# A change to a kernel

A Trainium2 kernel in raw Bass. Each change is traced through the code before it is run; then its result is given, and at the end why.

## The inputs

From the reference program:

~~~python
D_MODEL = 1024
BATCH = 1
SEQ = 1024
DEPTH = 2
GRID_W = 64
HEAD_DIM = D_MODEL // 16
GROUP_W = 4 * HEAD_DIM
MIX_WIDTH = 4 * GROUP_W
N_HEADS_A = 4
N_KV_A = 2
GQA_GROUP = N_HEADS_A // N_KV_A
N_HEADS_B = 4
MLA_Q_RANK = 3 * HEAD_DIM
MLA_KV_RANK = 2 * HEAD_DIM
MLA_NOPE = HEAD_DIM
MLA_ROPE = HEAD_DIM // 2
MLA_V = HEAD_DIM
N_HEADS_C = 4
DIFF_QK = HEAD_DIM // 2
DIFF_V = HEAD_DIM
N_HEADS_D = 4
NA_ROWS_MAX = 8
NA_COLS = 16
D_FF = 4 * D_MODEL
Q_BLOCK = 128
ROPE_BASE = 10000.0
EPS = 1e-6
A_COLS = (N_HEADS_A + 2 * N_KV_A) * HEAD_DIM
B_COLS = MLA_Q_RANK + MLA_KV_RANK + MLA_ROPE
C_COLS = 3 * GROUP_W
D_COLS = 3 * GROUP_W
IN_COLS = A_COLS + B_COLS + C_COLS + D_COLS
SPLITS = (A_COLS, A_COLS + B_COLS, A_COLS + B_COLS + C_COLS)
kernel_name = 'hybrid_parallel_heads_encoder'
_drawn_inputs = setup_inputs
def setup_inputs(seed: int = 0) -> dict:
    key = jax.random.key(seed)
    ks = jax.random.split(key, 26)
    L = DEPTH
    def dense(k, fan_in, fan_out):
        return jax.random.normal(k, (L, fan_in, fan_out), jnp.float32) * fan_in ** -0.5
    def gain(k, dim):
        return 1.0 + 0.02 * jax.random.normal(k, (L, dim), jnp.float32)
    def small(k, shape, sc):
        return sc * jax.random.normal(k, shape, jnp.float32)
    return {
        'x': jax.random.normal(ks[0], (BATCH, SEQ, D_MODEL), jnp.float32),
        'norm_mix_pre': gain(ks[1], D_MODEL),
        'norm_mix_post': gain(ks[2], D_MODEL),
        'norm_mlp_pre': gain(ks[3], D_MODEL),
        'norm_mlp_post': gain(ks[4], D_MODEL),
        'w_in': dense(ks[5], D_MODEL, IN_COLS),
        'a_q_norm': gain(ks[6], HEAD_DIM),
        'a_k_norm': gain(ks[7], HEAD_DIM),
        'b_cq_norm': gain(ks[8], MLA_Q_RANK),
        'b_ckv_norm': gain(ks[9], MLA_KV_RANK),
        'b_w_uq': dense(ks[10], MLA_Q_RANK, N_HEADS_B * (MLA_NOPE + MLA_ROPE)),
        'b_w_ukv': dense(ks[11], MLA_KV_RANK, N_HEADS_B * (MLA_NOPE + MLA_V)),
        'c_lambda_q1': small(ks[12], (L, DIFF_QK), 0.1),
        'c_lambda_k1': small(ks[13], (L, DIFF_QK), 0.1),
        'c_lambda_q2': small(ks[14], (L, DIFF_QK), 0.1),
        'c_lambda_k2': small(ks[15], (L, DIFF_QK), 0.1),
        'd_rel_bias': small(ks[16], (L, N_HEADS_D, 2 * NA_ROWS_MAX - 1, 2 * NA_COLS - 1), 0.1),
        'g_out_a': gain(ks[17], GROUP_W),
        'g_out_b': gain(ks[18], GROUP_W),
        'g_out_c': gain(ks[19], DIFF_V),
        'g_out_d': gain(ks[20], GROUP_W),
        'w_out': dense(ks[21], MIX_WIDTH, D_MODEL),
        'w_up': dense(ks[22], D_MODEL, D_FF),
        'w_down': dense(ks[23], D_FF, D_MODEL),
    }
def setup_inputs(seed=0):
    import zlib
    import numpy as np
    out = dict(_drawn_inputs(seed))
    spreads = {}
    factors = {'norm_mix_post': 2.98,
     'norm_mlp_pre': 3.546,
     'norm_mlp_post': 3.646,
     'a_q_norm': 7.639,
     'a_k_norm': 7.103,
     'b_cq_norm': 8.0,
     'b_ckv_norm': 3.879,
     'c_lambda_q2': 3.657,
     'c_lambda_k2': 2.975,
     'g_out_a': 5.992,
     'g_out_b': 6.314,
     'g_out_c': 8.0,
     'g_out_d': 6.119}
    for name, (base, spread) in spreads.items():
        noise = np.random.default_rng([zlib.crc32(name.encode()), seed]).standard_normal(out[name].shape)
        drawn = base * np.exp(spread * noise) if base else spread * noise
        out[name] = __import__('jax').numpy.asarray(drawn.astype(out[name].dtype))
    for name, factor in factors.items():
        out[name] = (out[name] * factor).astype(out[name].dtype)
    return out
~~~

## The kernel

This version passes the check below. Parts that the changes do not touch are left out, as marked.

~~~python
from contextlib import ExitStack
import math
import numpy as np
import concourse.bass as bass
from concourse import mybir
ALU = mybir.AluOpType
ACT = mybir.ActivationFunctionType
AX_X = mybir.AxisListType.X
F32 = mybir.dt.float32
F32R = mybir.dt.float32r
P = 128
SEQ, D, DEPTH = 1024, 1024, 2
NT = SEQ // P
KT = D // P
HALF = 512
HD = 64
GRID_W = 64
NHEAD = 4
B_Q, B_KV, B_ROPE = 3 * HD, 2 * HD, HD // 2
A0 = 0
# ... lines 21 to 25 left out
NA_R, NA_C = 8, 16
# ... lines 27 to 32 left out
REL_PAD = 64
REL_ROW = REL_N + 2 * REL_PAD
SKEW = 2 * GRID_W - 1
# ... lines 36 to 45 left out
    cb, sb = both(angles(t, B_ROPE))
# ... lines 47 to 79 left out
def build(nc, a, out):
    with ExitStack() as ctx:
        S = Sems(ctx, nc)
        x_copied = ctx.enter_context(nc.semaphore("x_copied"))
        skew_landed = ctx.enter_context(nc.semaphore("skew_landed"))
        def sb(c, name, shape, dt=F32):
            return c.enter_context(nc.sbuf_tensor(name, shape, dt))
# ... lines 87 to 93 left out
        h_hi = sb(ctx, "h_hi", [P, KT, SEQ], F32R)
        h_lo = sb(ctx, "h_lo", [P, KT, SEQ], F32R)
        eps_col = sb(ctx, "eps_col", [P, 1])
        rel_scratch = nc.dram_tensor("rel_scratch", (DEPTH, REL_ROW), F32).ap()
        skew = nc.dram_tensor("skew", (DEPTH, NHEAD * REL_R, GRID_W, SKEW), F32).ap()
# ... lines 99 to 135 left out
        HEAD = 2
# ... lines 137 to 141 left out
        def parts_done(units, n, rnd=None):
            count = sum(len(parts(units, u)) for u in range(n))
            return count if rnd is None else rnd * sum(len(parts(units, u)) for u in range(len(units))) + count
        def load_weights(sp, ring, units, rnd=None):
# ... lines 146 to 158 left out
        def landed(units, u, rnd=None):
            count = 16 * sum(len(units[v][0]) for v in range(u % 2, u + 1, 2))
            return count if rnd is None else rnd * (16 * sum(len(units[v][0]) for v in range(u % 2, len(units), 2))) + count
        def split_hi(act, ring, units, u, rnd=None):
            raw, hi, _ = ring
            if rnd is not None:
                act.wait_ge(S["gemm_done"], rnd * len(units) + (u + 1))
            elif u >= 2:
                act.wait_ge(S["gemm_done"], u - 1)
            part_list = parts(units, u)
            for j, part in enumerate(part_list):
                if j < len(part_list) - 1:
                    act.wait_ge(S["w_landed_head"], 16 if rnd is None else rnd * 16 + 16)
                else:
                    act.wait_ge(S[f"w_landed{u % 2}"], landed(units, u, rnd))
                for rows, cols in part:
                    last = nc.scalar.activation(hi[0:rows, u % 2, cols, :], raw[0:rows, u % 2, cols, :], ACT.Copy)
                last.then_inc(S["w_hi"], 1)
        def split_lo(pool, ring, units, u, rnd=None):
            raw, hi, lo = ring
            for j, part in enumerate(parts(units, u)):
                pool.wait_ge(S["w_hi"], parts_done(units, u, rnd) + (j + 1))
                for rows, cols in part:
                    last = nc.gpsimd.tensor_tensor(lo[0:rows, u % 2, cols, :], raw[0:rows, u % 2, cols, :],
                                                   hi[0:rows, u % 2, cols, :], ALU.subtract)
                last.then_inc(S["w_lo"], 1)
        def products(pe, dst, ring, units, u, x_hi, x_lo, rnd=None, before={}):
            _, hi, lo = ring
            rows_of = [rows for rows, cols in units[u][1] for _ in range(cols.start, cols.stop)]
            starts = [part[0][1].start for part in parts(units, u)]
            for k, rows in enumerate(rows_of):
                if k in starts:
                    pe.wait_ge(S["w_lo"], parts_done(units, u, rnd) + (starts.index(k) + 1 + (0 if rnd is None else 2)))
                if k in before:
                    before[k]()
                wh, wl = hi[0:rows, u % 2, k, :], lo[0:rows, u % 2, k, :]
                for n in range(2):
                    o = dst[:, n * HALF:(n + 1) * HALF]
                    tok = slice(n * HALF, (n + 1) * HALF)
                    nc.tensor.matmul(o, wh, x_hi[0:rows, k, tok], start=(k == 0), stop=False)
                    nc.tensor.matmul(o, wh, x_lo[0:rows, k, tok], start=False, stop=False)
                for n in range(2):
                    last = nc.tensor.matmul(dst[:, n * HALF:(n + 1) * HALF], wl,
                                            x_hi[0:rows, k, n * HALF:(n + 1) * HALF],
                                            start=False, stop=(k == len(rows_of) - 1))
            last.then_inc(S["gemm_done"], 1)
        FULL = [(P, slice(0, KT))]
        def full_unit(src):
            return ([(lambda w: w, src.rearrange("(k p) n -> p k n", p=P))], FULL)
        def transposes(pe, dst, src_of, n=8):
            for i in range(n):
                last = nc.tensor.transpose(dst[:, i * P:(i + 1) * P], src_of(i), ident[:, :])
            return last
        def row_vector(src):
            return src.partition_broadcast(P)
        def root(act, ss, width):
            return nc.scalar.activation(ss, ss, ACT.Sqrt, scale=1.0 / width, bias=eps_col[:, 0:1])
        def rstd(dve, ss, step):
            nc.vector.reciprocal(ss, ss).then_inc(S["dve_step"], 1)
            dve.wait_ge(S["dve_step"], step + 1)
            return step + 1
        def norm_stage(tag, ft, post_gain, pre_gain):
            post, pre = ft is not None, pre_gain is not None
            with ExitStack() as c, nc.Block() as block:
# ... lines 223 to 305 left out
                def _(dve):
                    step = 0
                    dve.wait_ge(S["gain_landed"], gains)
                    for t in range(NT + 2):
                        if post and t < NT:
                            dve.wait_ge(S["yroot_done"], t + 1)
                            step = rstd(dve, stat[:, 0, t:t + 1], step)
# ... lines 313 to 317 left out
                        if pre and 1 <= t <= NT:
                            s = t - 1
                            dve.wait_ge(S["root_done"], t)
                            step = rstd(dve, stat[:, 1, s:t], step)
                            if t >= 3:
                                dve.wait_ge(S["tr_done"], t - 2)
                            nc.vector.scalar_tensor_tensor(out=hn[:, s % 2, :], in0=x[:, s % 2, :],
                                                           scalar=stat[:, 1, s:t], in1=g_pre[:, :],
                                                           op0=ALU.mult, op1=ALU.mult).then_inc(S["norm_done"], 1)
                        if pre and t >= 2:
                            s = t - 2
                            dve.wait_ge(S["hi_done"], s + 1)
                            nc.vector.tensor_tensor(h_lo[:, :, s * P:(s + 1) * P],
                                                    h_ps[:, s % 2, :].rearrange("p (k n) -> p k n", k=KT),
                                                    h_hi[:, :, s * P:(s + 1) * P], ALU.subtract) \
                                .then_inc(S["lo_done"], 1)
            end_stage()
        def attention_stage(tag, maps, tiles, mix_cols, mix, combine=None):
# ... lines 336 to 347 left out
            with ExitStack() as c, nc.Block() as block:
# ... lines 349 to 357 left out
                t_ps = ps(c, f"t_ps_{tag}", [P, 2, HALF])
# ... lines 359 to 371 left out
                def _(pe):
                    def scores(n):
# ... lines 374 to 378 left out
                        for at in range(0, cnt * P, HALF):
                            w = min(HALF, cnt * P - at)
                            for j, (q, k) in enumerate(zip(q_of, k_of)):
                                last = nc.tensor.matmul(s_ps[:, n % 2, at:at + w], q(i),
                                                        k(first * P + at, first * P + at + w),
                                                        start=(j == 0), stop=(j == len(q_of) - 1))
                        last.then_inc(S["scores_done"], 1)
                    def turn(n):
                        m, i = seq(n)
                        pe.wait_ge(S["exp_done"], n + 1)
                        for p, k0, k1 in pieces(n):
                            if p >= 2:
                                pe.wait_ge(S["pt_lo"], p - 1)
                            transposes(pe, t_ps[:, p % 2, :],
                                       lambda k: prob[:, n % 2, (k0 + k) * P:(k0 + k + 1) * P], k1 - k0) \
                                .then_inc(S["ptr_done"], 1)
                    def values(g, half):
# ... lines 396 to 402 left out
                        for at in range(0, cut) if half == 0 else range(cut, len(steps)):
                            k, cols = steps[at]
                            for j, pt in enumerate((pt_h, pt_l)):
                                last = nc.tensor.matmul(ot_ps[:, cols], v[:, k, :],
# ... lines 407 to 409 left out
                        if half == 1:
                            last.then_inc(S["pv_done"], 1)
                    def finish(g):
# ... lines 413 to 416 left out
                        for j in range(2):
                            last = nc.tensor.matmul(o_ps[:, i + j, :], ot[:, g % 2, j * P:(j + 1) * P],
                                                    fold[:, :], start=True, stop=True)
                        last.then_inc(S["o_done"], 1)
                    scores(0)
                    scores(1)
                    for n in range(n_all + 3):
                        if n + 2 < n_all:
                            scores(n + 2)
                        if n < n_all:
                            turn(n)
# ... lines 428 to 432 left out
                def _(act):
                    def split(n):
# ... lines 435 to 439 left out
                        for p, k0, k1 in pieces(n):
                            act.wait_ge(S["ptr_done"], p + 1)
                            nc.scalar.activation(pt_h[:, g % 2, off + k0:off + k1, j * P:(j + 1) * P],
                                                 turned(p, k0, k1),
                                                 ACT.Copy).then_inc(S["pt_hi"], 1)
                    def lift(g):
# ... lines 446 to 448 left out
                        nc.scalar.activation(ot[:, g % 2, :], ot_ps[:, 0:2 * P], ACT.Copy) \
                            .then_inc(S["ot_done"], 1)
                    def exponential(n):
                        cnt = tiles[n % NT][1]
                        act.wait_ge(S["max_done"], n + 1)
                        if n >= 2:
                            act.wait_ge(S["ptr_done"], piece_end[n - 1])
                        nc.scalar.activation(prob[:, n % 2, 0:cnt * P], s_ps[:, n % 2, 0:cnt * P], ACT.Exp,
                                             scale=1.0 if tiles[n % NT][2] is None else -1.0, bias=nmax[:, n:n + 1], accum_out=z[:, n:n + 1]) \
# ... lines 458 to 467 left out
                def _(dve):
                    step = [0]
                    def after(ins):
                        step[0] += 1
                        ins.then_inc(S["dve_step"], 1)
                        dve.wait_ge(S["dve_step"], step[0])
                    def maximum(n):
# ... lines 475 to 478 left out
                        if bias is None:
                            nc.vector.tensor_reduce(nmax[:, n:n + 1], s, AX_X, ALU.max, negate=True) \
                                .then_inc(S["max_done"], 1)
                        else:
                            nc.vector.tensor_tensor_reduce(out=s, in0=s, in1=bias(m), scale=1.0,
                                                           scalar=MIN_START, op0=ALU.add, op1=ALU.min,
                                                           accum_out=nmax[:, n:n + 1]).then_inc(S["max_done"], 1)
                    def split(n):
                        m, i = seq(n)
                        g, j = n // 2, n % 2
                        off = tiles[i][0] - base_of[i // 2]
                        for p, k0, k1 in pieces(n):
                            dve.wait_ge(S["pt_hi"], p + 1)
                            at = (slice(None), g % 2, slice(off + k0, off + k1), slice(j * P, (j + 1) * P))
                            nc.vector.tensor_tensor(pt_l[at], turned(p, k0, k1), pt_h[at], ALU.subtract) \
                                .then_inc(S["pt_lo"], 1)
                    def divide(m):
                        zm = z[:, m * NT:(m + 1) * NT]
                        after(nc.vector.reciprocal(zm, zm))
                        dve.wait_ge(S["o_done"], (m + 1) * NT // 2)
                        zb = zm.unsqueeze(2).to_broadcast([P, NT, HD])
                        if combine is None:
                            nc.vector.tensor_tensor(mix[:, :, mix_cols(m)], o_ps[:, :, :], zb, ALU.mult) \
                                .then_inc(S["map_done"], 1)
                        else:
                            after(nc.vector.tensor_tensor(part[:, m % 2], o_ps[:, :, :], zb, ALU.mult))
                            if m % 2:
                                nc.vector.scalar_tensor_tensor(out=mix[:, :, mix_cols(m // 2)], in0=part[:, 1],
                                                               scalar=combine, in1=part[:, 0],
                                                               op0=ALU.mult, op1=ALU.add) \
                                    .then_inc(S["map_done"], 1)
                            else:
                                dve.sem_inc(S["map_done"], 1)
                    maximum(0)
                    maximum(1)
                    for n in range(n_all + 4):
                        if n + 2 < n_all:
                            maximum(n + 2)
                        if n < n_all:
                            split(n)
                        if n >= NT + 3 and (n - 3) % NT == 0:
                            divide((n - 3) // NT - 1)
            end_stage()
        def turn_values(pe, t_ps, u_sb, slot):
            return transposes(pe, t_ps[:, slot, :], lambda t: u_sb[:, slot, t * P:(t + 1) * P])
        with nc.Fori(0, DEPTH) as layer:
            def vec(name, lo=None, hi=None):
                v = a[name][bass.ds(layer, 1), :]
                return v if lo is None else v[:, lo:hi]
# ... lines 528 to 556 stand in the diff
                            for dst, name in ((cos, "cos_a"), (sin, "sin_a")):
                                sp.dma_start(dst[:, :, :], a[name].rearrange("(t p) d -> p t d", p=P)) \
                                    .then_inc(S["const_landed"], 16)
                            for h in range(3):
                                sp.dma_start(gain[:, h, :], row_vector(vec("a_k_norm" if h == 2 else "a_q_norm"))) \
# ... lines 562 to 600 stand in the diff
                            def after(ins):
# ... lines 602 to 660 stand in the diff
                    ckv_h = sb(cb, "ckv_h", [P, 1, SEQ], F32R)
                    ckv_l = sb(cb, "ckv_l", [P, 1, SEQ], F32R)
                    k_rope = sb(cb, "k_rope", [P, SEQ])
                    cs = sb(cb, "cos_sin", [P, SEQ])
                    R0, R1 = HD, HD + B_ROPE
                    with ExitStack() as c, nc.Block() as block:
                        ring = weight_ring(c, "b")
                        u_sb = sb(c, "b_u", [P, 3, SEQ])
                        sq = sb(c, "b_sq", [P, 3, SEQ])
                        r_sb = sb(c, "b_r", [P, 2, SEQ])
                        g_col = sb(c, "b_g", [P, 3])
                        rt = sb(c, "b_rt", [P, SEQ])
                        u_ps = ps(c, "b_u_ps", [P, 2, SEQ])
                        r_ps = ps(c, "b_r_ps", [P, 2, SEQ])
                        w = a["w_in"][layer]
                        def cols(c0, n):
                            return w[:, c0:c0 + n].rearrange("(k p) n -> p k n", p=P)
                        half = B_ROPE // 2
                        kr = B0 + B_Q + B_KV
                        units = [full_unit(w[:, B0:B0 + P]),
                                 ([(lambda w_: w_[:, :, 0:HD], cols(B0 + P, HD)),
                                   (lambda w_: w_[:, :, R0:R1], cols(kr, B_ROPE)),
                                   (lambda w_: w_[:, :, R1:R1 + half], cols(kr + half, half)),
                                   (lambda w_: w_[:, :, R1 + half:P], cols(kr, half))], FULL),
                                 full_unit(w[:, B0 + B_Q:B0 + B_Q + P])]
                        @block.sync
                        def _(sp):
                            load_weights(sp, ring, units)
                            sp.dma_start(cs[HD:P, :], a["cos_sin_b"]).then_inc(S["const_landed"], 16)
                            col = lambda v: v.rearrange("a p -> p a")
                            sp.dma_start(g_col[:, 0:1], col(vec("b_cq_norm", 0, P))).then_inc(S["const_landed"], 16)
                            sp.dma_start(g_col[0:HD, 1:2], col(vec("b_cq_norm", P, B_Q))).then_inc(S["const_landed"], 16)
                            sp.dma_start(g_col[:, 2:3], col(vec("b_ckv_norm"))).then_inc(S["const_landed"], 16)
                        @block.gpsimd
                        def _(pool):
                            for u in range(3):
                                split_lo(pool, ring, units, u)
                        @block.tensor
                        def _(pe):
                            def sums(r):
                                rows_of = (((0, P), (1, HD)), ((2, P),))[r]
                                pe.wait_ge(S["square_done"], 2 + r)
                                for n in range(2):
                                    for j, (u, rows) in enumerate(rows_of):
                                        last = nc.tensor.matmul(r_ps[:, r, n * HALF:(n + 1) * HALF], ones[0:rows, :],
                                                                sq[0:rows, u, n * HALF:(n + 1) * HALF],
                                                                start=(j == 0), stop=(j == len(rows_of) - 1))
                                last.then_inc(S["pe_step"], 1)
                            for u in range(3):
                                if u == 2:
                                    pe.wait_ge(S["gemm_out"], 1)
                                    pe.wait_ge(S["square_done"], 1)
                                products(pe, u_ps[:, u % 2, :], ring, units, u, h_hi, h_lo,
                                         before={KT // 2: lambda: sums(0)} if u == 2 else {})
                            sums(1)
                        @block.scalar
                        def _(act):
                            def unit_out(u):
                                act.wait_ge(S["gemm_done"], u + 1)
                                nc.scalar.activation(u_sb[:, u, :], u_ps[:, u % 2, :], ACT.Copy).then_inc(S["gemm_out"], 1)
                                nc.scalar.activation(sq[:, u, :], u_ps[:, u % 2, :], ACT.Square) \
                                    .then_inc(S["square_done"], 1)
                            def mean_root(r, width):
                                act.wait_ge(S["pe_step"], r + 1)
                                nc.scalar.activation(r_sb[:, r, :], r_ps[:, r, :], ACT.Sqrt, scale=1.0 / width,
                                                     bias=eps_col[:, 0:1]).then_inc(S["root_done"], 1)
                            def high(j, dst):
                                act.wait_ge(S["norm_done"], j + 1)
                                nc.scalar.activation(dst, u_sb[0:dst.shape[0], j, :], ACT.Copy).then_inc(S["hi_done"], 1)
                            split_hi(act, ring, units, 0)
                            split_hi(act, ring, units, 1)
                            unit_out(0)
                            split_hi(act, ring, units, 2)
                            unit_out(1)
                            mean_root(0, B_Q)
                            unit_out(2)
                            mean_root(1, B_KV)
# ... lines 738 to 741 left out
                        def _(dve):
                            step = 0
                            dve.wait_ge(S["const_landed"], 64)
                            dve.wait_ge(S["gemm_out"], 2)
                            nc.vector.tensor_tensor(k_rope[R0:R1, :], u_sb[R0:R1, 1, :], cs[R0:R1, :],
                                                    ALU.mult).then_inc(S["prep_done"], 1)
                            nc.vector.tensor_tensor(rt[R0:R1, :], u_sb[R1:P, 1, :], cs[R1:P, :],
                                                    ALU.mult).then_inc(S["prep_done"], 1)
                            dve.wait_ge(S["prep_done"], 2)
                            nc.vector.tensor_tensor(k_rope[R0:R1, :], k_rope[R0:R1, :], rt[R0:R1, :], ALU.add)
                            for r in range(2):
                                dve.wait_ge(S["root_done"], r + 1)
                                step = rstd(dve, r_sb[:, r, :], step)
                                for u, rows in (((0, P), (1, HD)) if r == 0 else ((2, P),)):
                                    nc.vector.scalar_tensor_tensor(out=u_sb[0:rows, u, :], in0=u_sb[0:rows, u, :],
                                                                   scalar=g_col[0:rows, u:u + 1], in1=r_sb[0:rows, r, :],
                                                                   op0=ALU.mult, op1=ALU.mult) \
                                        .then_inc(S["norm_done"], 1)
                            for j, (hi, lo) in enumerate(((cq_h[:, 0, :], cq_l[:, 0, :]),
                                                          (cq_h[0:HD, 1, :], cq_l[0:HD, 1, :]),
                                                          (ckv_h[:, 0, :], ckv_l[:, 0, :]))):
                                dve.wait_ge(S["hi_done"], j + 1)
                                nc.vector.tensor_tensor(lo, u_sb[0:hi.shape[0], j, :], hi, ALU.subtract)
                    end_stage()
                    with nc.Fori(0, NHEAD) as h, ExitStack() as ch:
                        q_h = sb(ch, "b_q_h", [P, SEQ], F32R)
                        q_l = sb(ch, "b_q_l", [P, SEQ], F32R)
                        k_h = sb(ch, "b_k_h", [P, SEQ], F32R)
                        k_l = sb(ch, "b_k_l", [P, SEQ], F32R)
                        v_s = sb(ch, "b_v_s", [P, NT, P], F32R)
                        QK = HD + B_ROPE
                        with ExitStack() as c, nc.Block() as block:
                            ring = weight_ring(c, "bh")
                            u_sb = sb(c, "bh_u", [P, 2, SEQ])
                            rt = sb(c, "bh_rt", [P, SEQ])
                            u_ps = ps(c, "bh_u_ps", [P, 2, SEQ])
                            t_ps = ps(c, "bh_t_ps", [P, 2, SEQ])
# ... lines 779 to 797 left out
                            def _(pe):
                                products(pe, u_ps[:, 0, :], ring, units, 0, cq_h, cq_l)
                                products(pe, u_ps[:, 1, :], ring, units, 1, ckv_h, ckv_l)
                                pe.wait_ge(S["gemm_out"], 2)
                                turn_values(pe, t_ps, u_sb, 1).then_inc(S["tt_done"], 1)
                            @block.scalar
                            def _(act):
# ... lines 805 to 807 left out
                                nc.scalar.activation(u_sb[:, 0, :], u_ps[:, 0, :], ACT.Copy, scale=QK ** -0.5) \
                                    .then_inc(S["gemm_out"], 1)
                                act.wait_ge(S["gemm_done"], 2)
                                nc.scalar.activation(u_sb[:, 1, :], u_ps[:, 1, :], ACT.Copy).then_inc(S["gemm_out"], 1)
                                nc.scalar.activation(k_h[0:HD, :], u_ps[0:HD, 1, :], ACT.Copy)
                                nc.scalar.activation(k_h[R0:R1, :], k_rope[R0:R1, :], ACT.Copy) \
                                    .then_inc(S["hi_done"], 1)
                                act.wait_ge(S["tt_done"], 1)
                                nc.scalar.activation(v_s[:, :, 0:HD],
                                                     t_ps[:, 1, :].rearrange("p (t d) -> p t d", t=NT)[:, :, HD:P],
                                                     ACT.Copy).then_inc(S["tt_hi"], 1)
                                act.wait_ge(S["prep_done"], 1)
                                nc.scalar.activation(q_h[0:QK, :], u_sb[0:QK, 0, :], ACT.Copy) \
                                    .then_inc(S["hi_done"], 1)
                            @block.vector
                            def _(dve):
                                dve.wait_ge(S["gemm_out"], 1)
                                nc.vector.tensor_tensor(rt[R0:R1, :], u_sb[R1:P, 0, :], cs[R1:P, :],
                                                        ALU.mult).then_inc(S["dve_step"], 1)
                                nc.vector.tensor_tensor(u_sb[R0:R1, 0, :], u_sb[R0:R1, 0, :], cs[R0:R1, :],
                                                        ALU.mult).then_inc(S["dve_step"], 1)
                                dve.wait_ge(S["dve_step"], 2)
                                nc.vector.tensor_tensor(u_sb[R0:R1, 0, :], u_sb[R0:R1, 0, :], rt[R0:R1, :],
                                                        ALU.add).then_inc(S["prep_done"], 1)
                                dve.wait_ge(S["hi_done"], 1)
                                nc.vector.tensor_tensor(k_l[0:HD, :], u_ps[0:HD, 1, :], k_h[0:HD, :], ALU.subtract)
                                nc.vector.tensor_tensor(k_l[R0:R1, :], k_rope[R0:R1, :], k_h[R0:R1, :], ALU.subtract)
                                dve.wait_ge(S["tt_hi"], 1)
# ... lines 836 to 838 left out
                                dve.wait_ge(S["hi_done"], 2)
# ... lines 840 to 847 left out
                def pair_stage(tag, c0, pair, scale, stack, v_s, extra_dma, extra_act, extra_dve):
                    with ExitStack() as c, nc.Block() as block:
# ... lines 850 to 852 left out
                        u_sb = sb(c, f"{tag}_u", [P, 1, SEQ])
                        u_ps = ps(c, f"{tag}_u_ps", [P, 3, SEQ])
                        t_ps = ps(c, f"{tag}_t_ps", [P, 1, SEQ])
# ... lines 856 to 858 left out
                        def _(sp):
# ... lines 860 to 862 left out
                            for j in range(2):
                                sp.wait_ge(S["hi_done"], j + 1)
                                sp.wait_ge(S["lo_done"], j + 1)
                                copies = stack(p_h[:, j], p_l[:, j], j == 1)
                                sent += len(copies)
                                for dst, src in copies:
                                    sp.dma_start(dst.bitcast(F32), src.bitcast(F32)).then_inc(S["stack_landed"], 16)
# ... lines 870 to 912 left out
                with ExitStack() as cc:
# ... lines 914 to 919 left out
                    with nc.Fori(0, 2) as pair, ExitStack() as ch:
                        qs = sb(ch, "c_q_s", [P, 4, SEQ], F32R)
                        ks = sb(ch, "c_k_s", [P, 4, SEQ], F32R)
                        v_s = sb(ch, "c_v_s", [P, NT, 2, P], F32R)
# ... lines 924 to 926 left out
                        def stack(hi, lo, is_k):
                            order = (hi, lo, hi, lo) if is_k else (hi, hi, lo, lo)
                            dst = ks if is_k else qs
# ... lines 930 to 944 left out
                        def lambda_sums(dve):
                            dve.wait_ge(S["gain_landed"], 80)
                            for j in range(2):
                                nc.vector.tensor_tensor_reduce(out=lj[:, :], in0=lv[:, 2 * j, :], in1=lv[:, 2 * j + 1, :],
                                                               scale=1.0, scalar=0.0, op0=ALU.mult, op1=ALU.add,
# ... lines 950 to 959 left out
                        maps = [([lambda i, m=m: qs[:, m, i * P:(i + 1) * P]],
# ... lines 961 to 963 left out
                        attention_stage("c", maps, tiles, lambda j: bass.ds(pair * P + (8 * HD + j * HD), HD),
                                        mix, combine=lam[:, 0:1])
                with nc.Fori(0, 2) as pair, ExitStack() as ch:
                    if True:
# ... lines 968 to 970 left out
                        v_s = sb(ch, "d_v_s", [P, NT, 2, P], F32R)
# ... lines 972 to 975 left out
                        def load_bias(sp):
# ... lines 977 to 980 left out
                            for r in range(2):
                                for h in range(2):
                                    row = layer * (NHEAD * REL_R) + pair * (2 * REL_R) + h * REL_R
                                    src = bass.AP(skew.tensor, row * (GRID_W * SKEW) + (GRID_W - 1),
# ... lines 985 to 1013 left out
                        maps = [([lambda i, h=h: qh[:, h, i * P:(i + 1) * P], lambda i, h=h: ql[:, h, i * P:(i + 1) * P]],
# ... lines 1015 to 1056 left out
                        def after(ins):
                            step[0] += 1
                            ins.then_inc(S["dve_step"], 1)
                            dve.wait_ge(S["dve_step"], step[0])
# ... lines 1061 to 1130 left out
                            nc.vector.tensor_copy(ft[:, u, :], u_ps[:, u % 2, :]).then_inc(S["gemm_out"], 1)
# ... lines 1132 to 1141 left out
                    u_ps = ps(c, "u_ps", [P, 2, SEQ])
# ... lines 1143 to 1235 left out
~~~

## The check

Each version is built for the chip and then run in the instruction-level simulator with its race detector on. The run must end, and the outputs must be finite and agree with the reference within bounds. A version can fail by a data race, a semaphore race, a deadlock, NaN or inf, wrong values, a read of memory that it has not written, or a refusal by the build. The simulator fills memory that was never written with NaN and refuses most reads of bytes that still belong to an earlier tile.

## Change 1, to the kernel above

~~~diff
--- before.py
+++ after.py
@@ -528,29 +528,37 @@
             norm_stage("mix_pre", None, None, vec("norm_mix_pre"))
             with ExitStack() as cm:
                 mix = sb(cm, "mix", [P, NT, D])
-                with nc.Fori(0, 2) as kv, ExitStack() as ca:
-                    q_h = sb(ca, "a_q_h", [P, 2, SEQ], F32R)
-                    q_l = sb(ca, "a_q_l", [P, 2, SEQ], F32R)
-                    k_s = sb(ca, "a_k_s", [P, SEQ], F32R)
-                    v_s = sb(ca, "a_v_s", [P, NT, P], F32R)
+                with ExitStack() as ca:
+                    q_h = sb(ca, "a_q_h", [P, 4, SEQ], F32R)
+                    q_l = sb(ca, "a_q_l", [P, 4, SEQ], F32R)
+                    k_s = sb(ca, "a_k_s", [P, 2, SEQ], F32R)
+                    v_s = sb(ca, "a_v_s", [P, 2, NT, P], F32R)
                     with ExitStack() as c, nc.Block() as block:
                         ring = weight_ring(c, "a")
                         u_sb = sb(c, "a_u", [P, 2, SEQ])
                         tok = sb(c, "a_tok", [P, NT, 3, HD])
                         sq = sb(c, "a_sq", [P, NT, 3, HD])
-                        rot = sb(c, "a_rot", [P, NT, 3, HD])
-                        dup = sb(c, "a_dup", [P, NT, 3, 2, HD])
-                        ss = sb(c, "a_ss", [P, NT * 3])
+                        rot = sq
+                        res = sb(c, "a_res", [P, NT, 3, HD])
+                        ss = sb(c, "a_ss", [P, 2, NT * 3])
                         gain = sb(c, "a_gain", [P, 3, HD])
                         cos = sb(c, "a_cos", [P, NT, HD])
                         sin = sb(c, "a_sin", [P, NT, HD])
                         u_ps = ps(c, "a_u_ps", [P, 2, SEQ])
                         t_ps = ps(c, "a_t_ps", [P, 2, SEQ])
                         w = a["w_in"][layer]
-                        units = [full_unit(w[:, bass.ds(kv * P + A0, P)]),
-                                 ([(lambda w_, j=j: w_[:, :, j * HD:(j + 1) * HD],
-                                    w[:, bass.ds(kv * HD + (A0 + (4 + 2 * j) * HD), HD)]
-                                    .rearrange("(k p) n -> p k n", p=P)) for j in range(2)], FULL)]
+                        units = []
+                        for kv in range(2):
+                            units.append(full_unit(w[:, A0 + kv * P:A0 + (kv + 1) * P]))
+                            units.append(([(lambda w_, j=j: w_[:, :, j * HD:(j + 1) * HD],
+                                            w[:, A0 + (4 + 2 * j + kv) * HD:A0 + (5 + 2 * j + kv) * HD]
+                                            .rearrange("(k p) n -> p k n", p=P)) for j in range(2)], FULL))
+                        back = [[t_ps[:, 0, :], t_ps[:, 1, :], u_ps[:, 0, :]],
+                                [u_ps[:, 0, :], u_ps[:, 1, :], t_ps[:, 0, :]]]
+                        def dst_h(kv, h):
+                            return q_h[:, 2 * kv + h, :] if h < 2 else k_s[:, kv, :]
+                        def v_part(t):
+                            return t.rearrange("p (t d) -> p t d", t=NT)
                         @block.sync
                         def _(sp):
                             load_weights(sp, ring, units)
@@ -562,39 +570,68 @@
                                     .then_inc(S["const_landed"], 16)
                         @block.gpsimd
                         def _(pool):
-                            for u in range(2):
+                            for u in range(4):
                                 split_lo(pool, ring, units, u)
                         @block.tensor
                         def _(pe):
-                            for u in range(2):
-                                products(pe, u_ps[:, u, :], ring, units, u, h_hi, h_lo)
-                            for u in range(2):
+                            def turn(u):
                                 pe.wait_ge(S["gemm_out"], u + 1)
-                                turn_values(pe, t_ps, u_sb, u).then_inc(S["tt_done"], 1)
-                            pe.wait_ge(S["prep_done"], 1)
-                            for h in range(3):
-                                dst = u_ps[:, h, :] if h < 2 else t_ps[:, 0, :]
-                                transposes(pe, dst, lambda t, h=h: dup[:, t, h].rearrange("p a d -> p (a d)")) \
-                                    .then_inc(S["ptr_done"], 1)
+                                if u >= 2:
+                                    pe.wait_ge(S["lo_done"], u - 1)
+                                turn_values(pe, t_ps, u_sb, u % 2).then_inc(S["tt_done"], 1)
+                            def turn_back(kv):
+                                pe.wait_ge(S["prep_done"], kv + 1)
+                                pe.wait_ge(S["gemm_out"], 3 + kv)
+                                if kv == 1:
+                                    pe.wait_ge(S["lo_done"], 3)
+                                for h in range(3):
+                                    transposes(pe, back[kv][h], lambda t: res[:, t, h, :].unsqueeze(1)
+                                               .to_broadcast([P, 2, HD])).then_inc(S["ptr_done"], 1)
+                            def product(u, before):
+                                if u >= 2:
+                                    pe.wait_ge(S["gemm_out"], u - 1)
+                                products(pe, u_ps[:, u % 2, :], ring, units, u, h_hi, h_lo, before=before)
+                            product(0, {})
+                            product(1, {HEAD: lambda: turn(0)})
+                            product(2, {HEAD: lambda: turn(1)})
+                            product(3, {KT - 1: lambda: turn_back(0)})
+                            turn(2)
+                            turn(3)
+                            turn_back(1)
                         @block.scalar
                         def _(act):
-                            for u in range(2):
-                                split_hi(act, ring, units, u)
-                            for u in range(2):
+                            def unit_out(u):
                                 act.wait_ge(S["gemm_done"], u + 1)
-                                nc.scalar.activation(u_sb[:, u, :], u_ps[:, u, :], ACT.Copy).then_inc(S["gemm_out"], 1)
-                            act.wait_ge(S["tt_done"], 2)
-                            nc.scalar.activation(v_s[:, :, 0:HD],
-                                                 t_ps[:, 1, :].rearrange("p (t d) -> p t d", t=NT)[:, :, HD:P],
-                                                 ACT.Copy).then_inc(S["tt_hi"], 1)
-                            act.wait_ge(S["dve_step"], 4)
-                            root(act, ss[:, :], HD).then_inc(S["root_done"], 1)
-                            for h in range(3):
-                                act.wait_ge(S["ptr_done"], h + 1)
-                                dst = q_h[:, h, :] if h < 2 else k_s[:, :]
-                                src = u_ps[:, h, :] if h < 2 else t_ps[:, 0, :]
-                                nc.scalar.activation(dst, src, ACT.Copy, scale=HD ** -0.5 if h < 2 else 1.0) \
-                                    .then_inc(S["hi_done"], 1)
+                                if u >= 2:
+                                    act.wait_ge(S["tt_done"], u - 1)
+                                nc.scalar.activation(u_sb[:, u % 2, :], u_ps[:, u % 2, :], ACT.Copy) \
+                                    .then_inc(S["gemm_out"], 1)
+                            def value_hi(kv):
+                                act.wait_ge(S["tt_done"], 2 * kv + 2)
+                                nc.scalar.activation(v_s[:, kv, :, 0:HD], v_part(t_ps[:, 1, :])[:, :, HD:P],
+                                                     ACT.Copy).then_inc(S["tt_hi"], 1)
+                            def mean_root(kv):
+                                act.wait_ge(S["square_done"], kv + 1)
+                                root(act, ss[:, kv, :], HD).then_inc(S["root_done"], 1)
+                            def back_hi(kv):
+                                for h in range(3):
+                                    act.wait_ge(S["ptr_done"], 3 * kv + h + 1)
+                                    nc.scalar.activation(dst_h(kv, h), back[kv][h], ACT.Copy,
+                                                         scale=HD ** -0.5 if h < 2 else 1.0).then_inc(S["hi_done"], 1)
+                            split_hi(act, ring, units, 0)
+                            split_hi(act, ring, units, 1)
+                            unit_out(0)
+                            split_hi(act, ring, units, 2)
+                            unit_out(1)
+                            split_hi(act, ring, units, 3)
+                            value_hi(0)
+                            mean_root(0)
+                            unit_out(2)
+                            back_hi(0)
+                            unit_out(3)
+                            value_hi(1)
+                            mean_root(1)
+                            back_hi(1)
                         @block.vector
                         def _(dve):
                             step = [0]
@@ -602,59 +639,58 @@
                                 step[0] += 1
                                 ins.then_inc(S["dve_step"], 1)
                                 dve.wait_ge(S["dve_step"], step[0])
-                            dve.wait_ge(S["tt_done"], 1)
-                            nc.vector.tensor_copy(tok[:, :, 0:2, :].rearrange("p t h d -> p t (h d)"),
-                                                  t_ps[:, 0, :].rearrange("p (t d) -> p t d", t=NT)) \
-                                .then_inc(S["dve_step"], 1)
-                            dve.wait_ge(S["tt_hi"], 1)
-                            nc.vector.tensor_copy(tok[:, :, 2, :],
-                                                  t_ps[:, 1, :].rearrange("p (t d) -> p t d", t=NT)[:, :, 0:HD]) \
-                                .then_inc(S["dve_step"], 1)
-                            nc.vector.tensor_tensor(v_s[:, :, HD:P],
-                                                    t_ps[:, 1, :].rearrange("p (t d) -> p t d", t=NT)[:, :, HD:P],
-                                                    v_s[:, :, 0:HD], ALU.subtract).then_inc(S["tt_lo"], 1)
-                            step[0] = 2
-                            dve.wait_ge(S["dve_step"], 2)
                             flat = tok[:, :, :, :].rearrange("p t h d -> p (t h) d")
-                            after(nc.vector.tensor_tensor(sq[:, :, :, :].rearrange("p t h d -> p (t h) d"),
-                                                          flat, flat, ALU.mult))
-                            after(nc.vector.tensor_reduce(ss[:, :], sq[:, :, :, :].rearrange("p t h d -> p (t h) d"),
-                                                          AX_X, ALU.add))
-                            dve.wait_ge(S["root_done"], 1)
-                            step[0] = rstd(dve, ss[:, :], step[0])
-                            after(nc.vector.tensor_tensor(flat, flat,
-                                                          ss[:, :].unsqueeze(2).to_broadcast([P, NT * 3, HD]), ALU.mult))
-                            dve.wait_ge(S["const_landed"], 80)
-                            gb = gain[:, :, :].rearrange("p h d -> p (h d)").unsqueeze(1).to_broadcast([P, NT, 3 * HD])
-                            after(nc.vector.tensor_tensor(tok[:, :, :, :].rearrange("p t h d -> p t (h d)"),
-                                                          tok[:, :, :, :].rearrange("p t h d -> p t (h d)"), gb, ALU.mult))
-                            q4 = HD // 4
-                            for d0 in range(0, HD, 2 * q4):
-                                for f, g in ((d0, d0 + q4), (d0 + q4, d0)):
-                                    nc.vector.tensor_tensor(
-                                        rot[:, :, :, f:f + q4], tok[:, :, :, g:g + q4],
-                                        sin[:, :, f:f + q4].unsqueeze(2).to_broadcast([P, NT, 3, q4]), ALU.mult) \
-                                        .then_inc(S["dve_step"], 1)
-                                    step[0] += 1
-                            dve.wait_ge(S["dve_step"], step[0])
-                            after(nc.vector.tensor_tensor(tok[:, :, :, :], tok[:, :, :, :],
-                                                          cos[:, :, :].unsqueeze(2).to_broadcast([P, NT, 3, HD]), ALU.mult))
-                            for j in range(2):
-                                last = nc.vector.tensor_tensor(
-                                    dup[:, :, :, j, :].rearrange("p t h d -> p (t h) d"), flat,
-                                    rot[:, :, :, :].rearrange("p t h d -> p (t h) d"), ALU.add)
-                                last.then_inc(S["prep_done" if j else "prep2_done"], 1)
-                            for h in range(2):
-                                dve.wait_ge(S["hi_done"], h + 1)
-                                nc.vector.scalar_tensor_tensor(out=q_l[:, h, :], in0=u_ps[:, h, :], scalar=HD ** -0.5,
-                                                               in1=q_h[:, h, :], op0=ALU.mult, op1=ALU.subtract)
-                            dve.wait_ge(S["hi_done"], 3)
-                            nc.vector.tensor_tensor(k_s[HD:P, :], t_ps[HD:P, 0, :], k_s[HD:P, :], ALU.subtract)
+                            by_token = tok[:, :, :, :].rearrange("p t h d -> p t (h d)")
+                            sq_flat = sq[:, :, :, :].rearrange("p t h d -> p (t h) d")
+                            for kv in range(2):
+                                dve.wait_ge(S["tt_done"], 2 * kv + 1)
+                                nc.vector.tensor_copy(tok[:, :, 0:2, :].rearrange("p t h d -> p t (h d)"),
+                                                      v_part(t_ps[:, 0, :])).then_inc(S["dve_step"], 1)
+                                dve.wait_ge(S["tt_hi"], kv + 1)
+                                nc.vector.tensor_copy(tok[:, :, 2, :], v_part(t_ps[:, 1, :])[:, :, 0:HD]) \
+                                    .then_inc(S["dve_step"], 1)
+                                nc.vector.tensor_tensor(v_s[:, kv, :, HD:P], v_part(t_ps[:, 1, :])[:, :, HD:P],
+                                                        v_s[:, kv, :, 0:HD], ALU.subtract)
+                                step[0] += 2
+                                dve.wait_ge(S["dve_step"], step[0])
+                                after(nc.vector.tensor_tensor(sq_flat, flat, flat, ALU.mult))
+                                nc.vector.tensor_reduce(ss[:, kv, :], sq_flat, AX_X, ALU.add).then_inc(S["square_done"], 1)
+                                dve.wait_ge(S["square_done"], kv + 1)
+                                dve.wait_ge(S["const_landed"], 80)
+                                gb = gain[:, :, :].rearrange("p h d -> p (h d)").unsqueeze(1).to_broadcast([P, NT, 3 * HD])
+                                after(nc.vector.tensor_tensor(by_token, by_token, gb, ALU.mult))
+                                dve.wait_ge(S["root_done"], kv + 1)
+                                step[0] = rstd(dve, ss[:, kv, :], step[0])
+                                after(nc.vector.tensor_tensor(flat, flat, ss[:, kv, :].unsqueeze(2)
+                                                              .to_broadcast([P, NT * 3, HD]), ALU.mult))
+                                q4 = HD // 4
+                                for d0 in range(0, HD, 2 * q4):
+                                    for f, g in ((d0, d0 + q4), (d0 + q4, d0)):
+                                        nc.vector.tensor_tensor(
+                                            rot[:, :, :, f:f + q4], tok[:, :, :, g:g + q4],
+                                            sin[:, :, f:f + q4].unsqueeze(2).to_broadcast([P, NT, 3, q4]), ALU.mult) \
+                                            .then_inc(S["dve_step"], 1)
+                                        step[0] += 1
+                                dve.wait_ge(S["dve_step"], step[0])
+                                after(nc.vector.tensor_tensor(tok[:, :, :, :], tok[:, :, :, :],
+                                                              cos[:, :, :].unsqueeze(2).to_broadcast([P, NT, 3, HD]), ALU.mult))
+                                if kv == 1:
+                                    dve.wait_ge(S["ptr_done"], 3)
+                                nc.vector.tensor_tensor(res[:, :, :, :].rearrange("p t h d -> p (t h) d"), flat,
+                                                        rot[:, :, :, :].rearrange("p t h d -> p (t h) d"),
+                                                        ALU.add).then_inc(S["prep_done"], 1)
+                                for h in range(2):
+                                    dve.wait_ge(S["hi_done"], 3 * kv + h + 1)
+                                    nc.vector.scalar_tensor_tensor(out=q_l[:, 2 * kv + h, :], in0=back[kv][h],
+                                                                   scalar=HD ** -0.5, in1=dst_h(kv, h), op0=ALU.mult,
+                                                                   op1=ALU.subtract).then_inc(S["lo_done"], 1)
+                                dve.wait_ge(S["hi_done"], 3 * kv + 3)
+                                nc.vector.tensor_tensor(k_s[HD:P, kv, :], back[kv][2][HD:P, :], k_s[HD:P, kv, :],
+                                                        ALU.subtract).then_inc(S["lo_done"], 1)
                     end_stage()
-                    maps = [([lambda i, h=h: q_h[:, h, i * P:(i + 1) * P], lambda i, h=h: q_l[:, h, i * P:(i + 1) * P]],
-                             [lambda x0, x1: k_s[:, x0:x1]] * 2, v_s) for h in range(2)]
-                    attention_stage("a", maps, [(0, NT, None)] * NT,
-                                    lambda m: bass.ds(kv * P + m * HD, HD), mix)
+                    maps = [([lambda i, m=m: q_h[:, m, i * P:(i + 1) * P], lambda i, m=m: q_l[:, m, i * P:(i + 1) * P]],
+                             [lambda x0, x1, m=m: k_s[:, m // 2, x0:x1]] * 2, v_s[:, m // 2]) for m in range(4)]
+                    attention_stage("a", maps, [(0, NT, None)] * NT, lambda m: slice(m * HD, (m + 1) * HD), mix)
                 with ExitStack() as cb:
                     cq_h = sb(cb, "cq_h", [P, 2, SEQ], F32R)
                     cq_l = sb(cb, "cq_l", [P, 2, SEQ], F32R)
~~~

### Trace

1. Hunks in order.
- Allocation: the `Fori` over `kv` goes. `q_h`, `q_l` become [P,4,SEQ], `k_s` [P,2,SEQ], `v_s` [P,2,NT,P]. `rot` aliases `sq`, `dup` becomes `res`, and `ss` gets a kv index.
- Units: four, with static columns. `back` names PSUM for the turned-back tiles.
- Pool: four `split_lo` calls.
- PE: `turn`, `turn_back`, `product`, using `before` hooks. Semaphores `gemm_out`, `lo_done`, `tt_done`, `prep_done`, `ptr_done`.
- ACT: new order of splits, `unit_out`, `value_hi`, `mean_root`, `back_hi`.
- DVE: loop over kv, gain before rstd, `square_done` and `lo_done` added, `tt_lo` and `prep2_done` removed.
- Attention: four maps in one call.

2. Space. PSUM: `u_ps` 8 KiB + `t_ps` 8 KiB = 16 KiB, unchanged. SBUF bytes per partition: h_hi+h_lo 65536, mix 32768, q 32768, k 8192, v 8192, ring 24576 (three tiles indexed [P,2,KT,P]; the allocation is left out), u_sb 8192, tok+sq+res 18432, ss 192, gain 768, cos+sin 4096, eps 4. Sum 203716. The Trainium skill (SBUF page) gives about 208 KiB = 212992 usable. The roughly 9 KB left hold `ident`, `ones`, `fold`: about 1.3 KB if they are [P,128], [P,128] and [P,64]. It fits. The attention stage holds 147460 plus about 43 KB for prob, pt_h, pt_l, ot. It fits.

3. Columns. kv=1, j=1: `A0 + (4+2+1)*HD`; before, `kv*HD + A0 + 6*HD`. Equal. The full unit is `A0 + kv*P`, equal. DMAs per slot: slot 0 units 0,2 give `landed` 16, 32; slot 1 units 1,3 give 32, 64. `load_weights` is partly left out; it serves three units in the b stage with the same helpers.

4. First trips. PE runs product(0), giving `gemm_done` 1. ACT, after splits 0 and 1, does unit_out(0): `gemm_out` 1. product(1) at k=2 calls turn(0), waiting `gemm_out` 1, which no later PE work gates. t_ps[0] is written: `tt_done` 1. product(2) waits `gemm_out` 1 before u_ps[0] is overwritten. split_hi(2) waits `gemm_done` 1, before unit_out(1). At k=2 turn(1) waits `gemm_out` 2: ACT needs `gemm_done` 2, already given. `tt_done` 2.

5. Middle. product(3) waits `gemm_out` 2, so u_ps[1] is free. split_hi(3) waits `gemm_done` 2. Can turn_back(0) at k=7 deadlock inside product(3)? It needs `prep_done` 1 and `gemm_out` 3. ACT after split_hi(3): value_hi(0) needs `tt_done` 2; mean_root(0) needs `square_done` 1; unit_out(2) needs `gemm_done` 3 and `tt_done` 1. DVE needs `tt_done` 1, `tt_hi` 1, constants 80 (2 tables + 3 gains = 5×16) and `root_done` 1. Nothing needs `gemm_done` 4. The loop is open.

6. What does turn_back(0) overwrite? t_ps[0]: read by the tok copy, whose `dve_step` was awaited. t_ps[1]: read by ACT (`tt_hi`) and by the v_s subtract, which lost its increment. Is that subtract ordered? `prep_done` 1 is attached to a later DVE instruction, and the Trainium skill (PSUM page) calls VectorE's queue strict FIFO. FIFO alone says nothing about data visibility, but between the subtract and the add stand `after(...)` waits, each on a later DVE instruction on the same in-order pipe, with drains between them. The read is finished well before. The b stage relies on the same form: `k_h[0:HD]` has no increment and the following activation carries `hi_done`. u_ps[0]: read by unit_out(2), `gemm_out` 3. Closed.

7. Does transposing inside an open accumulation damage it? The group is in u_ps[1], two banks; the transposes write t_ps[0], t_ps[1] and u_ps[0]. `first_mm` clears only its own bank. Closed. turn(0) and turn(1) write t_ps, also other banks.

8. turn(2): `gemm_out` 3, `lo_done` 1. t_ps[0] was read by ACT (hi_done 1) and then DVE (lo_done 1). turn(3): `gemm_out` 4, `lo_done` 2 covers t_ps[1]. unit_out(3) writes u_sb[1] after `tt_done` 2; unit_out(2) writes u_sb[0] after `tt_done` 1. turn_back(1): `prep_done` 2, `gemm_out` 4, `lo_done` 3. u_ps[0] was last read for the kv=0 key, lo_done 3. u_ps[1] was read by unit_out(3). t_ps[0] was read by the kv=1 tok copy before prep_done 2. All free.

9. ACT late order: back_hi(0), unit_out(3), value_hi(1) with `tt_done` 4. PE reaches turn(3) needing `lo_done` 2, which follows hi_done 2 from back_hi(0). DVE reaches kv=1 after lo_done 3, waits `tt_done` 3, then `tt_hi` 2. Totals: ptr_done 6, hi_done 6, lo_done 6. No cycle.

10. DVE aliasing. `rot = sq`: the reduce reads sq and `square_done` is awaited before rot is written. For kv=1, sq and tok are overwritten after `hi_done` 1, which follows ptr_done, which follows prep_done 1, so the add's reads are finished. `res` is rewritten after `ptr_done` 3, when PE has read it. `step[0] += 2` matches the two copies. `rstd` waits step+1, `rot` adds four. No later wait is met early.

11. Values. Squares are taken before the gain, so the mean is unchanged; gain and rstd commute apart from rounding. rot reads tok after both products. q_l = scaled PSUM minus q_h; k_s[HD:P] keeps the low part. Heads 0,1 use kv 0 and 2,3 use kv 1 through `m // 2`; output columns `m*HD` equal `kv*P + m*HD` of the old loop.

12. New operand: `res[:, t, h, :].unsqueeze(1).to_broadcast([P, 2, HD])` into `nc.tensor.transpose`. Its free size is 2×64 = 128, matching 128 output partitions; partitions come from dim 0 and the later step is 0. The Trainium skill states that an engine operand is a start address with step/num pairs, so a zero step is encodable. FWL's step range does not matter for fp32. Whether the builder demands a 2-D input here cannot be told from the printed lines; the old code flattened `dup`. `h` is read inside the loop trip, so late binding is harmless.

13. Attention with four maps: n_all = 32 and divide fires at n = 11, 19, 27, 35 within `n_all + 4` = 36 trips. Stage c already drives several maps through the same routine. `v_s[:, m // 2]` gives [P,NT,P] and `v[:, k, :]` indexes it properly. Some lines guarding `o_ps` between maps are left out.

14. No ordering, value or space fault was found. The riskiest new access is turn_back(0) over u_ps[0] and t_ps within product(3), closed by `pe.wait_ge(S["gemm_out"], 3 + kv)` together with `prep_done`. The remaining doubt is the builder's view of the broadcast transpose input. The forecast is a pass.

Verdict before the run: it passes the check (chance of passing: 84 in 100).

### Result

The version was refused by the build.

~~~text
AssertionError: matmul: the stationary operand (lhsT) lowers to [[1536, 128], [0, 2], [1, 64]], which must be a [K, M] pattern with exactly one free dimension (got 3 dims including the partition dim); slice or rearrange lhsT so its free dims merge (the compiler back end: "RHS AP can only have one free dimension")
  line 193, in products: before[k]()
  line 597, in <lambda>: product(3, {KT - 1: lambda: turn_back(0)})
  line 588, in turn_back: transposes(pe, back[kv][h], lambda t: res[:, t, h, :].unsqueeze(1)
  line 210, in transposes: last = nc.tensor.transpose(dst[:, i * P:(i + 1) * P], src_of(i), ident[:, :])
~~~

## Trying a fix

Step 12 left this open: whether the builder takes the broadcast. It lowers `res[:, t, h, :]` to `[[1536, 128], [0, 2], [1, 64]]`; step 0 and step 1 cannot merge, so the stationary operand has two free dims. The repair tried here stores both copies adjacently, as `dup` did, without adding SBUF.

~~~diff
--- before.py
+++ after.py
@@ -538,7 +538,7 @@
                         u_sb = sb(c, "a_u", [P, 2, SEQ])
                         tok = sb(c, "a_tok", [P, NT, 3, HD])
-                        sq = sb(c, "a_sq", [P, NT, 3, HD])
+                        res = sb(c, "a_res", [P, NT, 3, 2, HD])
+                        sq = res[:, :, :, 0, :]
                         rot = sq
-                        res = sb(c, "a_res", [P, NT, 3, HD])
                         ss = sb(c, "a_ss", [P, 2, NT * 3])
                         gain = sb(c, "a_gain", [P, 3, HD])
@@ -586,6 +586,6 @@
                                     pe.wait_ge(S["lo_done"], 3)
                                 for h in range(3):
-                                    transposes(pe, back[kv][h], lambda t: res[:, t, h, :].unsqueeze(1)
-                                               .to_broadcast([P, 2, HD])).then_inc(S["ptr_done"], 1)
+                                    transposes(pe, back[kv][h], lambda t: res[:, t, h].rearrange("p a d -> p (a d)")) \
+                                        .then_inc(S["ptr_done"], 1)
                             def product(u, before):
                                 if u >= 2:
@@ -677,7 +677,7 @@
                                 if kv == 1:
                                     dve.wait_ge(S["ptr_done"], 3)
-                                nc.vector.tensor_tensor(res[:, :, :, :].rearrange("p t h d -> p (t h) d"), flat,
-                                                        rot[:, :, :, :].rearrange("p t h d -> p (t h) d"),
-                                                        ALU.add).then_inc(S["prep_done"], 1)
+                                after(nc.vector.tensor_tensor(res[:, :, :, 1, :].rearrange("p t h d -> p (t h) d"),
+                                                              flat, sq_flat, ALU.add))
+                                nc.vector.tensor_tensor(sq_flat, flat, sq_flat, ALU.add).then_inc(S["prep_done"], 1)
                                 for h in range(2):
                                     dve.wait_ge(S["hi_done"], 3 * kv + h + 1)
~~~

Each transpose now reads 128 adjacent elements. `res` takes 12288 bytes and holds `sq` and `rot`, so the SBUF total stays the same. The first add is awaited before the second overwrites `rot`; `prep_done` follows both. At kv 1 the squares overwrite `res` only after `hi_done` 3, which follows `ptr_done` 3. The remaining risks are the strided view and a fault later in the build or run, such as in the left-out weight loading. Chance of passing: 83 in 100.

The patched version passed the check.

The run confirms that one run of 128 elements satisfies the build, and that the aliased layout passes the race detector and the value check; the patched version was not run on a chip. The patch cures the fault for the check. It gives up the single add per `kv`: a second add waits for the first because it overwrites `rot`. No hunk was tested alone. No other printed transpose source needs mending.

## Why change 1 failed

The rule comes from the message: the stationary operand must be a [K, M] pattern with exactly one free dimension. The two free dims would merge only if the outer step were 64, the length of the inner run. Before the change, `dup` held both copies side by side, and `dup[:, t, h].rearrange("p a d -> p (a d)")` merged them into one run.

On a chip. The build refuses this version, so no program exists and nothing reaches a chip.

The trace in hindsight. Step 12 reached the operand and went wrong. It argued that "a zero step is encodable" from the general form of an engine operand and matched only the size, 2×64 = 128. That form does not say how many free dims the stationary operand may have. The step left the builder's demand open, yet step 14 forecast a pass. It also noted that "the old code flattened `dup`" without asking why: the old kernel spent a second DVE add and double the storage to give PE one run, and the other transpose sources printed are single-run slices too. The patched version pays for the second add again, but not for extra storage, since `sq` and `rot` now lie in one half of `res`.

Step 6 is loose: it credits "drains between them", while the Trainium skill (VectorE page) says the drain does not make a same-engine read-after-write safe. The case there is a PSUM read that must end before PE overwrites the bank; the later awaited DVE increments on a strict FIFO engine carry it, as that step also says.

To carry over. When a change replaces a materialised copy by a broadcast view feeding a matmul or transpose, write out the stationary operand's [step, count] pairs and check that its free dims merge into one; a zero step over a run of 64 does not.
